# A change to a kernel

A Trainium2 kernel in raw Bass. Each change is traced through the code before it is run; then its result is given, and at the end why.

## The inputs

From the reference program:

~~~python
D_MODEL = 1024
BATCH = 1
SEQ = 128
DEPTH = 1
DEC_BATCH = 1
DEC_SEQ = 1024
PAST_LEN = 128
GRID_W = 64
MLA_HEADS = 8
QK_NOPE = 64
QK_ROPE = 32
V_DIM = 64
Q_LORA = 384
KV_LORA = 256
ROPE_BASE = 10000.0
Q_BLOCK = 128
HG_HEADS = 4
HG_DK = 128
HG_DV = 128
HG_WIDTH = HG_HEADS * HG_DV
HG_CHUNK = 16
D_FF = 2816
CONV_W = 3
EPS = 1e-6
IN_SPLITS = [Q_LORA, KV_LORA, QK_ROPE,
             HG_HEADS * HG_DK,
             HG_HEADS * HG_DK,
             HG_HEADS * HG_DK,
             HG_WIDTH,
             HG_WIDTH,
             D_MODEL,
             D_MODEL]
D_IN = sum(IN_SPLITS)
kernel_name = 'mla_hgrn2_convglu_prefix_diffusion_step'
_drawn_inputs = setup_inputs
def setup_inputs(seed: int = 0) -> dict:
    key = jax.random.key(seed)
    ks = iter(jax.random.split(key, 40))
    def nrm(shape, scale):
        return jax.random.normal(next(ks), shape, jnp.float32) * scale
    def gain(shape):
        return 1.0 + nrm(shape, 0.02)
    D = D_MODEL
    return {
        'x_prompt': nrm((BATCH, SEQ, D), 1.0),
        'x_sample': nrm((DEC_BATCH, DEC_SEQ, D), 1.0),
        'cache_ckv': nrm((DEC_BATCH, DEPTH, PAST_LEN, KV_LORA), 1.0),
        'cache_krope': nrm((DEC_BATCH, DEPTH, PAST_LEN, QK_ROPE), 1.0),
        'state_hgrn_fwd': nrm((DEC_BATCH, DEPTH, HG_HEADS, HG_DK, HG_DV), 0.3),
        'state_hgrn_bwd': nrm((DEC_BATCH, DEPTH, HG_HEADS, HG_DK, HG_DV), 0.3),
        'c': nrm((DEC_BATCH, D), 1.0),
        'c_ctx': nrm((D,), 1.0),
        'w_mod': nrm((DEPTH, D, 6 * D), D ** -0.5),
        'b_mod': nrm((DEPTH, 6 * D), 0.01),
        'g_mix': gain((DEPTH, D)),
        'w_in': nrm((DEPTH, D, D_IN), D ** -0.5),
        'g_q': gain((DEPTH, Q_LORA)),
        'w_uq': nrm((DEPTH, Q_LORA, MLA_HEADS * (QK_NOPE + QK_ROPE)), Q_LORA ** -0.5),
        'g_kv': gain((DEPTH, KV_LORA)),
        'w_ukv': nrm((DEPTH, KV_LORA, MLA_HEADS * (QK_NOPE + V_DIM)), KV_LORA ** -0.5),
        'w_mla_o': nrm((DEPTH, MLA_HEADS * V_DIM, D), (MLA_HEADS * V_DIM) ** -0.5),
        'lb_param': nrm((DEPTH + 1, 2, HG_HEADS * HG_DK), 0.5),
        'g_hg': gain((DEPTH, HG_WIDTH)),
        'w_hg_o': nrm((DEPTH, HG_WIDTH, D), HG_WIDTH ** -0.5),
        'w_out': nrm((DEPTH, D, D), D ** -0.5),
        'g_ffn': gain((DEPTH, D)),
        'w_ffn_in': nrm((DEPTH, D, 2 * D_FF), D ** -0.5),
        'conv_w': nrm((DEPTH, CONV_W, D_FF), CONV_W ** -0.5),
        'conv_b': nrm((DEPTH, D_FF), 0.01),
        'w_ffn_out': nrm((DEPTH, D_FF, D), D_FF ** -0.5),
        'g_final': gain((D,)),
    }
def setup_inputs(seed=0):
    import zlib
    import numpy as np
    out = dict(_drawn_inputs(seed))
    spreads = {}
    factors = {'cache_ckv': 8.0,
     'cache_krope': 8.0,
     'state_hgrn_fwd': 49.656,
     'state_hgrn_bwd': 49.599,
     'b_mod': 3.693,
     'g_mix': 3.286,
     'g_q': 8.0,
     'g_kv': 8.585,
     'g_hg': 8.0,
     'g_ffn': 4.082,
     'conv_b': 36.405,
     'g_final': 7.73}
    for name, (base, spread) in spreads.items():
        noise = np.random.default_rng([zlib.crc32(name.encode()), seed]).standard_normal(out[name].shape)
        drawn = base * np.exp(spread * noise) if base else spread * noise
        out[name] = jnp.asarray(drawn.astype(out[name].dtype))
    for name, factor in factors.items():
        out[name] = (out[name] * factor).astype(out[name].dtype)
    return out
~~~

## The kernel

This version passes the check below. Parts that the changes do not touch are left out, as marked.

~~~python
import numpy as np
import concourse.bass as bass
from concourse import mybir
from contextlib import ExitStack
F32 = mybir.dt.float32
F32R = mybir.dt.float32r
I32 = mybir.dt.int32
ACT = mybir.ActivationFunctionType
ALU = mybir.AluOpType
AX = mybir.AxisListType
P = 128
D = 1024
# ... lines 13 to 16 left out
CH, NCH = 384, 3
# ... lines 18 to 44 left out
class Arena:
    def __init__(self, nc, offset):
        self.nc, self.at = nc, offset
    def __call__(self, name, shape, dtype=F32):
        size = int(np.prod(shape[1:])) * 4
        t = self.nc.alloc_sbuf_tensor_at(name, list(shape), dtype, offset=self.at)
        self.at += (size + 31) // 32 * 32
        return t
class Signals:
    def __init__(self, nc, ctx, prefix):
        self.nc, self.prefix, self.all = nc, prefix, []
        ctx.callback(self.clear)
    def __call__(self, name):
        self.all.append(self.nc.alloc_semaphore(f"{self.prefix}_{name}"))
        return self.all[-1]
    def clear(self):
        self.nc.clear_and_free_semaphores(self.all)
        self.nc.all_engine_barrier()
def tok3(t):
    return t.rearrange("p (j c) -> p j c", j=NCH)
class WeightStream:
    def __init__(self, nc, arena, sems, tag):
        self.nc = nc
        self.raw = [arena(f"{tag}_w_raw{s}", [P, KD, P]) for s in range(2)]
        self.hi = [arena(f"{tag}_w_hi{s}", [P, KD, P], F32R) for s in range(2)]
        self.lo = [arena(f"{tag}_w_lo{s}", [P, KD, P], F32R) for s in range(2)]
        self.loaded = [sems(f"w_loaded{s}") for s in range(2)]
        self.hi_ready = sems("w_hi_ready")
        self.lo_ready = sems("w_lo_ready")
        self.used = sems("w_used")
    def load(self, sp, c, s, pairs, free=True):
# ... lines 76 to 90 left out
def gemm_chunk(pe, psum, w_hi, w_lo, x_hi, x_lo, kts, before=None):
    last = None
    n, total = 0, 3 * len(kts)
    for (wk, xk) in kts:
        if before:
            before(xk)
        for w, x in ((w_hi, x_hi), (w_hi, x_lo), (w_lo, x_hi)):
            for j in range(NCH):
                last = pe.matmul(psum[:, j, 0:CH], w(wk), x(xk)[:, j * CH:(j + 1) * CH],
# ... lines 100 to 102 left out
ROWS = slice(0, NCH * BLOCK)
class Norm:
    def __init__(self, arena, sems, tag, cst, kts, width, rb=None):
        self.cst, self.kts, self.width = cst, kts, width
        self.sq = [arena(f"{tag}_sq{i}", [P, NT]) for i in range(2)]
        self.acc = arena(f"{tag}_acc", [P, NT])
        self.stat = arena(f"{tag}_stat", [P, CH])
        self.rb = arena(f"{tag}_rb", [P, NT]) if rb is None else rb
        self.sq_ready = sems(f"{tag}_sq_ready")
        self.acc_ready = sems(f"{tag}_acc_ready")
        self.sums_ready = sems(f"{tag}_sums_ready")
        self.std_ready = sems(f"{tag}_std_ready")
        self.rstd_ready = sems(f"{tag}_rstd_ready")
        self.rbp_ready = sems(f"{tag}_rbp_ready")
        self.rb_ready = sems(f"{tag}_rb_ready")
# ... lines 118 to 128 left out
    def pe_sums(self, pe, psum):
        pe.wait_ge(self.acc_ready, self.kts - 1)
        for g in range(NCH):
            last = pe.matmul(psum[BLOCK * g:BLOCK * (g + 1), 0:CH], self.cst.ones[:, 0:BLOCK], self.acc[:, g * CH:(g + 1) * CH],
                             start=True, stop=True)
        last.then_inc(self.sums_ready, 1)
    def act_std(self, act, psum):
        act.wait_ge(self.sums_ready, 1)
        act.activation(self.stat[ROWS, :], psum[ROWS, 0:CH], ACT.Sqrt, scale=1.0 / self.width,
# ... lines 138 to 141 left out
    def pe_broadcast(self, pe, psum3):
        pe.wait_ge(self.rstd_ready, 1)
        for g in range(NCH):
            row = slice(BLOCK * g, BLOCK * g + 1)
            last = pe.matmul(psum3[:, g, 0:CH], self.cst.ones[row, :], self.stat[row, :], start=True, stop=True)
        last.then_inc(self.rbp_ready, 1)
    def act_broadcast(self, act, psum3):
        act.wait_ge(self.rbp_ready, 1)
        act.activation(tok3(self.rb[:, :]), psum3[:, 0:NCH, 0:CH], ACT.Copy).then_inc(self.rb_ready, 1)
class Constants:
    def __init__(self, arena):
        self.ident = arena("ident", [P, P])
        self.ones = arena("ones", [P, P])
        self.eps = arena("eps", [P, 8])
        self.cols_a = arena("cols_a", [P, NA])
        self.cols_b = arena("cols_b", [P, NB])
        self.mod = arena("mod", [P, 48, 2])
        self.gain_mix = arena("gain_mix", [P, KD, 2])
        self.gain_ffn = arena("gain_ffn", [P, KD, 2])
        self.lb = arena("lb", [P, 8])
        self.lb1 = arena("lb1", [P, 8])
# ... lines 163 to 172 left out
class LowRank:
    def __init__(self, nc, offset):
        keep = Arena(nc, offset)
        self.q_at = offset
        self.qn_hi, self.qn_lo = keep("qn_hi", [P, 3, NT], F32R), keep("qn_lo", [P, 3, NT], F32R)
        self.c_hi, self.c_lo = keep("ckv_hi", [P, 2, NK], F32R), keep("ckv_lo", [P, 2, NK], F32R)
        self.k_at = keep.at
        self.k_hi = [keep(f"k_hi{e}", [P, NK], F32R) for e in range(2)]
        self.k_lo = [keep(f"k_lo{e}", [P, NK], F32R) for e in range(2)]
        self.rope = keep("rope", [P, NT])
        self.end = keep.at
        self.pqkv = keep("pqkv", [P, 5, NT])
        self.rb_q = Arena(nc, keep.at)("rb_q", [P, NT])
        self.pkr, self.key = keep("pkr", [P, NT]), keep("key", [P, NK])
        self.out_ckv, self.out_kr = keep("out_ckv", [P, KVL]), keep("out_kr", [P, ROPE])
        self.sig_at = keep.at
H_STREAMS = (("f", 1), ("b", 2), ("v", 3), ("q", 0), ("o", 4))
GATE_CHUNKS = 2 * KD
LOW_CHUNKS = (("kv", 0), ("kv", 1), ("kr", 0), ("pq", 0), ("pq", 1), ("pq", 2))
def chunk_order():
    heads = [[(kind, h) for kind, _ in H_STREAMS] for h in range(HH)]
    gates = [("g", n) for n in range(GATE_CHUNKS)]
    order = list(heads[0])
    for h in range(1, HH):
        order += [gates[h - 1]] + heads[h]
    return tuple(order + gates[3:9] + list(LOW_CHUNKS) + gates[9:])
CHUNKS = chunk_order()
TOTAL = len(CHUNKS)
SLOTS = NCH * TOTAL
BY_DVE_KINDS = ("q", "o", "kv", "kr", "pq")
HG_PHASE, HG_FIRST = 18, 15
LOW_FIRST = NCH * CHUNKS.index(LOW_CHUNKS[0])
MOD_SLOTS = (6, 7, 8, 9, 10, 11, 12, 13)
MODS = len(MOD_SLOTS)
def slot_kind(s):
    return CHUNKS[s // NCH][0]
def sigmoid_uses():
    table, users, n = {}, [], 0
    dma = [0] * SIG_RING
    for s in range(SLOTS):
        if slot_kind(s) in ("q", "o", "g"):
            u = len(users)
            before = users[u - SIG_RING] if u >= SIG_RING else None
            if slot_kind(s) == "g":
                dma[u % SIG_RING] += 1
            table[s] = (u, before, dma[u % SIG_RING])
            users.append(s)
    return table
SIG_RING = 3
SIG_USE = sigmoid_uses()
def freed_counts():
    table, act, dve = [], 0, 0
    for s in range(SLOTS):
        if slot_kind(s) in BY_DVE_KINDS:
            dve += 1
            table.append(("dve", dve))
        elif slot_kind(s) == "g":
            table.append(("sigmoid", SIG_USE[s][0] + 1))
# ... lines 231 to 235 left out
def schedule():
    at = {s: [] for s in range(SLOTS)}
# ... lines 238 to 281 left out
def sibling_view(t, first, n, b):
    base = t[:, 0, first:first + n]
    return bass.AP(base.tensor, base.offset, [base.ap[0], [2 * b, n // (2 * b)], [NT + b, 2], [1, b]])
def halves(t, plane, g, b):
    v = t[:, plane, g * CH:(g + 1) * CH].rearrange("p (n h b) -> p n h b", h=2, b=b)
    return v[:, :, 0, :], v[:, :, 1, :]
def block_totals(t, plane, g, b):
    n = CH // (2 * b)
    v = t[:, plane, 2 * n * g:2 * n * (g + 1)].rearrange("p (n h) -> p n h", h=2)
    return [v[:, :, h].unsqueeze(2).to_broadcast([P, n, b]) for h in range(2)]
QUARTERS = 4
QW = D // QUARTERS
QK = KD // QUARTERS
TAKEN_BY_ACT = (5, 11, 17)
# ... lines 296 to 302 stand in the diff
        first = Arena(nc, base)
        x_rows = [first(f"x_rows{t}", [P, D]) for t in range(TILES)]
        assert first.at <= base + KD * NT * 4
        first = Arena(nc, base + KD * NT * 4)
# ... lines 307 to 310 left out
        assert first.at <= base + 2 * KD * NT * 4
        first = Arena(nc, upper)
# ... lines 313 to 316 left out
        last = Arena(nc, low.sig_at - 2 * NT * 4 - KD * 32 * 4)
        cc = last("cc", [P, KD, 32])
        y = [last(f"a1_y{i}", [P, NT]) for i in range(2)]
        early = Arena(nc, upper)
# ... lines 321 to 337 left out
        orow = Arena(nc, rows_at)("ostat", [P, CH])
        lbt = early("lbt", [P, 24])
        assert early.at <= low.sig_at - 2 * NT * 4 - KD * 32 * 4
        over = Arena(nc, early_end)
        w_mod = [over(f"s2_w_mod{i}", [P, KD, 512]) for i in range(2)]
        w2_hi = Arena(nc, early_end - NT * 4)("w_chunk2_hi", [P, KD, P], F32R)
        w2_lo = over("w_chunk2_lo", [P, KD, P], F32R)
        assert first_end <= over.at - KD * P * 4 and over.at <= w_mod_end
        k_tok = Arena(nc, early_end)("k_tok", [P, 2, TILES, P])
        osq = kd
        sigt = [Arena(nc, low.sig_at + i * CH * 4)(f"sig{i}", [P, CH]) for i in range(SIG_RING)]
        pqkv, pkr, key, rope = low.pqkv, low.pkr, low.key, low.rope
        norm_kv = Norm(Arena(nc, low.q_at), sems, "nkv", cst, 2, KVL)
        norm_q = Norm(Arena(nc, low.q_at), sems, "nq", cst, 3, QL, low.rb_q)
        small = Arena(nc, low.q_at + 5 * NT * 4)
        ckv_rows, kr_rows = small("ckv_rows", [P, KVL]), small("kr_rows", [P, 96])
        ckv_t = small("ckv_t", [P, 2, PAST])
# ... lines 355 to 361 stand in the diff
        cc_clear, silu_ready, cc_ready, lb_exp, lb_step = sems("cc_clear"), sems("silu_ready"), sems("cc_ready"), sems("lb_exp"), sems("lb_step")
        x_loaded, sq_done, x_std, x_rstd = [sems(f"x_loaded{t}") for t in range(TILES)], sems("x_sq"), sems("x_std"), sems("x_rstd")
        xs_ready, xt_ps = sems("x_scaling_ready"), sems("x_transposed")
        xt_dve, xt_act = sems("x_t_by_dve"), sems("x_t_by_act")
# ... lines 366 to 391 left out
        def bank(n, width=CH):
            return psum[:, n, 0:width]
        def slot_bank(s):
            c, j = divmod(s, NCH)
            return bank(NCH + j if c == 1 else j)
# ... lines 397 to 405 left out
        def columns(c):
            kind, n = CHUNKS[c]
# ... lines 408 to 422 left out
        with nc.Block() as block:
            @block.sync
            def _(sp):
                def load(c):
                    s = c % 2
                    if CHUNKS[c][0] == "kr":
# ... lines 429 to 434 left out
                        sp.wait_ge(mod_ps, n - 1)
                    sp.dma_start(w_mod[n % 2][:, :, :], io["w_mod"][:, (4 + n) * 512:(5 + n) * 512]
                                 .rearrange("(k p) n -> p k n", p=P)).then_inc(wm_loaded[n % 2], 16)
                def store_gate(s):
# ... lines 439 to 444 stand in the diff
                def item(kind, h):
                    if kind == "L" and h == 0:
                        sp.wait_ge(mod_ps, MODS)
                    if kind == "L":
# ... lines 449 to 462 left out
                    if kind == "up_load":
                        sp.wait_ge(q_split_done, 1)
                        sp.wait_ge(ckv_out_t, 1)
                        sp.dma_start(up.raw[:, :, :], io["w_ukv"].rearrange("(k p) n -> p k n", p=P)).then_inc(up_loaded, 16)
# ... lines 467 to 484 left out
                for s in range(SLOTS):
                    c, j = divmod(s, NCH)
# ... lines 487 to 494 left out
                    if s > 0 and slot_kind(s - 1) == "g":
# ... lines 496 to 505 left out
                    if s == LOW_FIRST + 16:
                        sp.wait_ge(outs, 1)
                        sp.dma_start(io["new_krope"], out_kr[:, :]).then_inc(stored, 16)
# ... lines 509 to 516 stand in the diff
                sp.wait_ge(stored, 32)
            @block.tensor
            def _(pe):
                def product(s, k, n):
                    c, j = divmod(s, NCH)
                    wx, hx = ((0, h_hi), (0, h_lo), (1, h_hi))[n]
                    return pe.matmul(slot_bank(s), weights(c)[wx][:, k, :], hx[:, k, j * CH:(j + 1) * CH],
# ... lines 524 to 564 left out
                def first_chunks(k):
# ... lines 566 to 568 left out
                    for c in range(2):
                        if k == 0:
                            pe.wait_ge(w.lo_ready, c + 1)
                        for n in range(3):
                            for j in range(NCH):
                                last = product(NCH * c + j, k, n)
# ... lines 575 to 578 left out
                def bank_product(s):
                    c, j = divmod(s, NCH)
                    pe.wait_ge(w.lo_ready, c + 1)
                    freed(pe, s - NCH if c > 2 else s - 2 * NCH)
# ... lines 583 to 596 left out
                def mod_columns(n):
                    pe.wait_ge(mod_row, n + 1)
                    if n == 0:
                        freed(pe, 2 * NCH - 1)
# ... lines 601 to 606 left out
                def item(kind, h, lv):
# ... lines 608 to 611 left out
                    if kind == "T":
# ... lines 613 to 616 left out
                        pe.wait_ge(by_act, FREED[NCH * CHUNKS.index(("v", h)) + NCH - 1][1])
# ... lines 618 to 623 left out
                    if kind == "L":
                        for g in range(3):
                            n = 3 * lv + g
                            if lv == 0:
                                if g == 0:
                                    pe.wait_ge(kd_ready, h + 1)
                                    pe.wait_ge(f_step, 3 * h + 3)
                                    pe.wait_ge(by_dve, FREED[NCH * CHUNKS.index(("q", h)) + NCH - 1][1])
# ... lines 632 to 716 left out
                    if kind == "S":
                        pe.wait_ge(osq_ready, 3 * h + 3)
                        for g in range(NCH):
                            last = pe.matmul(psum[BLOCK * g:BLOCK * (g + 1), S_BANK, 0:CH], cst.ones[:, 0:BLOCK],
                                             osq[:, g * CH:(g + 1) * CH], start=True, stop=True)
                        last.then_inc(s_ps, 1)
                    if kind == "R":
                        pe.wait_ge(rstd_ready, h + 1)
                        pe.wait_ge(gated_ready, 3 * h + 3)
                        for g in range(NCH):
                            row = slice(BLOCK * g, BLOCK * g + 1)
                            last = pe.matmul(psum[:, rb_bank(g), 0:CH], cst.ones[row, :], orow[row, :], start=True, stop=True)
# ... lines 729 to 761 left out
                for s in range(SLOTS):
                    if s >= 2 * NCH:
# ... lines 764 to 767 left out
            def _(act):
                def split(c):
# ... lines 770 to 777 left out
                    if CHUNKS[c][0] == "kr":
# ... lines 779 to 783 left out
                def evict(s):
                    c, j = divmod(s, NCH)
                    kind, h = CHUNKS[c]
                    cols = slice(j * CH, (j + 1) * CH)
# ... lines 788 to 799 left out
                    else:
                        u, before, stores = SIG_USE[s]
                        if before is not None:
                            if slot_kind(before) == "g":
                                act.wait_ge(g_stored[u % SIG_RING], 16 * (stores - (kind == "g")))
                            else:
                                freed(act, before)
                        act.activation(sigt[u % SIG_RING][:, :], bank(j), ACT.Sigmoid).then_inc(sig_done, 1)
                def item(kind, h, lv):
# ... lines 809 to 813 left out
                    if kind == "K":
# ... lines 815 to 821 left out
                        for g in range(3):
# ... lines 823 to 826 left out
                            act.activation(k_level[lv % 2][:, g * CH:(g + 1) * CH].rearrange("p (n h b) -> p n h b", h=2, b=b),
                                           sibling_view(kk, g * CH, CH, b), ACT.Copy).then_inc(kl_ready, 1)
# ... lines 829 to 843 left out
                    if kind == "O":
                        for g in range(3):
                            act.wait_ge(o_ps, 3 * h + g + 1)
                            act.activation(osq[:, g * CH:(g + 1) * CH], bank(o_bank(g)), ACT.Square).then_inc(osq_ready, 1)
                    if kind == "S":
# ... lines 849 to 851 left out
                        act.activation(orow[ROWS, :], psum[ROWS, S_BANK, 0:CH], ACT.Sqrt, scale=1.0 / DK,
# ... lines 853 to 861 left out
                    if kind == "cache":
                        act.wait_ge(cache_copied, 1)
                        act.activation(low.c_hi[:, :, TL:KEY_CTX], ckv_t[:, :, :], ACT.Copy).then_inc(cache_hi, 1)
                    if kind == "kv_apply":
                        for k in range(2):
                            act.wait_ge(y_ready, k + 1)
                            for dst, a, b in places(k, low.c_hi):
                                last = act.activation(dst, pqkv[:, 3 + k, a:b], ACT.Copy)
                            last.then_inc(y_hi, 1)
                    if kind == "key":
                        act.wait_ge(key_ready, 1)
                        act.activation(low.k_hi[0][r, :], key[r, :], ACT.Copy)
                        act.activation(low.k_hi[1][r, :], key[r, :], ACT.Copy).then_inc(key_hi, 1)
# ... lines 875 to 884 left out
                    if kind == "q_apply":
                        for k in range(3):
                            act.wait_ge(y_ready, 2 + k + 1)
                            act.activation(low.qn_hi[:, k, :], pqkv[:, k, :], ACT.Copy).then_inc(y_hi, 1)
                    if kind == "up_split":
                        act.wait_ge(up_loaded, 16)
                        up.split_hi(act).then_inc(up_hi_ready, 1)
# ... lines 892 to 907 left out
                def split_h(k):
# ... lines 909 to 911 left out
                    act.activation(h_hi[:, k, :], y[k % 2][:, :], ACT.Copy).then_inc(h_hi_ready, 1)
# ... lines 913 to 946 left out
            def _(pool):
                def item(kind, h, lv):
# ... lines 949 to 953 left out
                    if kind == "K":
# ... lines 955 to 965 left out
                        for g in range(3):
# ... lines 967 to 969 left out
                            lower, _ = halves(kk, 0, g, b)
                            _, of_upper = block_totals(tot[lv - 1], 0, g, b)
                            pool.tensor_tensor(lower, lower, of_upper, ALU.mult)
                            _, upper = halves(kk, 1, g, b)
                            of_lower, _ = block_totals(tot[lv - 1], 1, g, b)
                            pool.tensor_tensor(upper, upper, of_lower, ALU.mult).then_inc(k_upd, 1)
# ... lines 976 to 1011 left out
            def _(dve):
                def evict(s):
# ... lines 1014 to 1016 left out
                    if kind == "q":
                        u, _, _ = SIG_USE[s]
# ... lines 1019 to 1021 left out
                        dve.tensor_tensor(q[:, cols], bank(j), sigt[u % SIG_RING][:, :], ALU.mult).then_inc(by_dve, 1)
                    elif kind == "o":
                        u, _, _ = SIG_USE[s]
# ... lines 1025 to 1029 left out
                        dve.scalar_tensor_tensor(gate[h % 2][:, cols], bank(j), cst.a("g_hg", h), sigt[u % SIG_RING][:, :],
# ... lines 1031 to 1037 left out
                    elif kind == "kr":
                        dve.wait_ge(b_ps, s + 1)
                        dve.tensor_copy(pkr[64:128, cols], psum[64:128, j, 0:CH]).then_inc(by_dve, 1)
                def item(kind, h, lv):
                    if kind == "F":
# ... lines 1043 to 1045 left out
                        dve.wait_ge(by_act, FREED[NCH * CHUNKS.index(("b", h)) + NCH - 1][1])
# ... lines 1047 to 1054 left out
                    if kind == "Q":
# ... lines 1056 to 1058 left out
                        dve.wait_ge(by_dve, FREED[NCH * CHUNKS.index(("q", h)) + NCH - 1][1])
# ... lines 1060 to 1062 left out
                    if kind == "L":
# ... lines 1064 to 1068 left out
                        for g in range(3):
# ... lines 1070 to 1080 left out
                            lower, _ = halves(qd, 0, g, b)
                            _, of_upper = block_totals(tot[lv - 1], 1, g, b)
                            dve.tensor_tensor(lower, lower, of_upper, ALU.mult)
                            _, upper = halves(qd, 1, g, b)
                            of_lower, _ = block_totals(tot[lv - 1], 0, g, b)
                            dve.tensor_tensor(upper, upper, of_lower, ALU.mult).then_inc(q_upd, 1)
# ... lines 1087 to 1110 left out
                    if kind == "O":
                        for g in range(3):
                            cols = slice(g * CH, (g + 1) * CH)
                            dve.wait_ge(osq_ready, 3 * h + g + 1)
                            if g == 0:
                                dve.wait_ge(by_dve, FREED[NCH * CHUNKS.index(("o", h)) + NCH - 1][1])
# ... lines 1117 to 1121 left out
                    if kind == "R":
                        dve.wait_ge(gated_ready, 3 * h + 3)
                        dve.wait_ge(rb_ps, h + 1)
                        for g in range(3):
                            cols = slice(g * CH, (g + 1) * CH)
# ... lines 1127 to 1152 left out
                    if kind == "key":
                        dve.wait_ge(key_hi, 1)
                        for b in range(2):
                            dve.tensor_tensor(low.k_lo[b][r, :], key[r, :], low.k_hi[b][r, :], ALU.subtract)
# ... lines 1157 to 1216 left out
                def split_h(k):
                    dve.wait_ge(h_hi_ready, k + 1)
                    dve.tensor_tensor(h_lo[:, k, :], y[k % 2][:, :], h_hi[:, k, :], ALU.subtract).then_inc(h_lo_ready, 1)
# ... lines 1220 to 1243 left out
                for s in range(SLOTS):
# ... lines 1245 to 1291 left out
class HeadTops:
    def __init__(self, sems, low, cst, q_hi, tops, maxima, mx_hi, mx_lo, banks, order):
        self.low, self.cst, self.banks = low, cst, banks
        self.q_hi, self.tops, self.maxima, self.mx_hi, self.mx_lo = q_hi, tops, maxima, mx_hi, mx_lo
        self.order = order
        self.at = {item: n for n, item in enumerate(order)}
        self.full, self.taken = sems("tops_full"), sems("tops_taken")
        self.max_step, self.mx_hi_ready, self.mx_lo_ready = sems("max_step"), sems("mx_hi_ready"), sems("mx_lo_ready")
    def pe(self, pe, h, kind, u):
# ... lines 1301 to 1303 left out
        ps, low, q = self.banks[n % 2], self.low, self.q_hi[h % 2]
        k = low.k_hi[h % 2]
# ... lines 1306 to 1348 left out
class UpWeights:
    def __init__(self, nc, offset):
        arena = Arena(nc, offset)
        self.raw = arena("ukv_raw", [P, 2, D])
        self.k_hi, self.k_lo = arena("uk_hi", [P, 2, 512], F32R), arena("uk_lo", [P, 2, 512], F32R)
        self.v_hi, self.v_lo = arena("uv_hi", [P, 2, 512], F32R), arena("uv_lo", [P, 2, 512], F32R)
        self.end = arena.at
# ... lines 1356 to 1365 left out
class MergeHome:
    def __init__(self, nc, below, upper, end):
        kb = KD // 2
        late = Arena(nc, below)
        self.y = [late(f"merge_y{i}", [P, NT]) for i in range(2)]
        self.den = [late(f"o_den{i}", [P, NT]) for i in range(2)]
        self.wo_raw = [late("wo_raw_m0", [P, D])]
        self.den9, self.rden9 = late("den9_last", [P, TILES]), late("rden9_last", [P, TILES])
        assert late.at <= upper
        here = Arena(nc, upper)
        self.rows = [here(f"o_rows{i}", [P, NT]) for i in range(2)]
        self.w_raw = [here(f"s6_w_raw{s}", [P, kb, P]) for s in range(2)]
        self.w_hi = [here(f"s6_w_hi{s}", [P, kb, P], F32R) for s in range(2)]
        self.w_lo = [here(f"s6_w_lo{s}", [P, kb, P], F32R) for s in range(2)]
        self.gates = [here(f"merge_gates{i}", [P, NT]) for i in range(2)]
        self.ready_end = here.at
        mla_hi, mla_lo = here("mla_hi", [P, kb, NT], F32R), here("mla_lo", [P, kb, NT], F32R)
        self.wo_raw.append(here("wo_raw_m1", [P, D]))
        assert here.at <= end
        last = Arena(nc, end)
        self.x_hi = [last("hg_hi", [P, kb, NT], F32R), mla_hi]
        self.x_lo = [last("hg_lo", [P, kb, NT], F32R), mla_lo]
        assert last.at <= HIGH
        top = Arena(nc, HIGH - 32 - kb * 2 * D * 4)
        self.wo_hi = [top(f"wo_hi{k}", [P, D], F32R) for k in range(kb)]
        self.wo_lo = [top(f"wo_lo{k}", [P, D], F32R) for k in range(kb)]
        self.top = HIGH - 32 - kb * 2 * D * 4
def stage_attention(nc, io, cst, sems, psum, lower, more, low, up, home):
    sems.prefix = "s4"
    X_HEAD = 3
    x_loaded, x_hi_ready, x_lo_ready = [sems(f"x_loaded{i}") for i in range(2)], sems("x_hi_ready"), sems("x_lo_ready")
    w_loaded, w_hi_ready, w_lo_ready, g_loaded = sems("w_loaded"), sems("w_hi_ready"), sems("w_lo_ready"), sems("g_loaded")
    assert home.ready_end <= low.k_at
    vst_hi = [more(f"vst_hi{i}", [P, 512], F32R) for i in range(3)]
    vst_lo = [more(f"vst_lo{i}", [P, 512], F32R) for i in range(3)]
    v_uses = [len(range(i, 10, V_RING)) for i in range(V_RING)]
    q_at = lower.at
    q_hi = [lower(f"q_hi{e}", [P, NT], F32R) for e in range(2)]
    q_lo = [lower(f"q_lo{e}", [P, NT], F32R) for e in range(2)]
    qf = lower("qf", [P, NT])
    v_hi, v_lo = [None, None], [None, None]
    v_hi[0], v_lo[0] = lower("v_hi0", [P, 10, P], F32R), lower("v_lo0", [P, 10, P], F32R)
    tops, maxima = lower("att_tops", [P, 8, 3]), lower("att_maxima", [P, TILES])
    mx_hi, mx_lo = lower("mx_hi", [P, P], F32R), lower("mx_lo", [P, P], F32R)
    den9, rden9 = [lower(f"den9_{i}", [P, TILES]) for i in range(2)], [lower(f"rden9_{i}", [P, TILES]) for i in range(2)]
    qst = [Arena(nc, lower.at + i * NT * 4)(f"qst{i}", [P, NT]) for i in range(2)]
    v_hi[1], v_lo[1] = lower("v_hi1", [P, 10, P], F32R), lower("v_lo1", [P, 10, P], F32R)
    b_only = Arena(nc, lower.at)
    prob = [lower(f"prob{i}", [P, TL]) for i in range(2)]
    p_hi = [lower(f"p_hi{i}", [P, TL], F32R) for i in range(P_RING)]
    p_lo = [lower(f"p_lo{i}", [P, TL], F32R) for i in range(P_RING)]
    o_raw = [lower(f"o_raw{i}", [P, NT]) for i in range(2)]
# ... lines 1418 to 1424 left out
    assert max(b_only.at, raw_home.at) <= lower.at
# ... lines 1426 to 1433 left out
    top = HeadTops(sems, low, cst, q_hi, tops, maxima, mx_hi, mx_lo, ps_m, tops_order)
# ... lines 1435 to 1447 left out
    def cut(kind, u):
        if kind == "k":
            return ((0, 512), (512, TL), (TL, NK))[u]
        if kind == "q":
            return u * CH, (u + 1) * CH
# ... lines 1453 to 1456 left out
    def lo_of(h, k):
        if k in POOL_LO:
            return lo_pool, len(POOL_LO) * h + POOL_LO.index(k) + 1
        return lo_dve, (10 - len(POOL_LO)) * h + k - sum(x < k for x in POOL_LO) + 1
    def walk(unit, item):
# ... lines 1462 to 1480 left out
        for h in range(HEADS):
            for kind, u in HEAD_ITEMS:
# ... lines 1483 to 1494 left out
                elif kind == "S" and u >= 10:
                    if h < HEADS - 1:
                        item("S", u - 10, h + 1)
                else:
                    item(kind, u, h)
    def sync(sp):
        sp.dma_start(uq_raw[:, :, :], io["w_uq"].rearrange("(k p) n -> p k n", p=P)).then_inc(uq_loaded, 16)
        def unit(kind, x, u):
            n = B_AT[kind, x, u]
            if kind == "k" and u == 2:
                sp.wait_ge(u_dve, n + 1)
                for name, src in (("k_hi", kst_hi), ("k_lo", kst_lo)):
                    sp.dma_start(io[name][x * P:(x + 1) * P, :], src[x % 2][:, :].bitcast(F32)).then_inc(k_stored[x % 2], 16)
# ... lines 1508 to 1512 left out
        def load_k(h):
# ... lines 1514 to 1517 left out
            for dst, name in ((low.k_hi, "k_hi"), (low.k_lo, "k_lo")):
# ... lines 1519 to 1536 left out
        def item(kind, u, h):
# ... lines 1538 to 1546 left out
            if kind == "O":
                store(h)
# ... lines 1549 to 1566 left out
        def load_merge(k):
            if k == 0:
                sp.wait_ge(u_full, len(B_UNITS))
            if k < KD // 2:
                if k >= 2:
                    sp.wait_ge(x_lo_ready, k - 1)
                sp.dma_start(home.rows[k % 2][:, :], io["o_hg"][k * P:(k + 1) * P, :]).then_inc(x_loaded[k % 2], 16)
                return
            w = io["w_hg_o"].rearrange("(k p) n -> p k n", p=P)
            for c in range(2):
                sp.dma_start(home.w_raw[c][:, :, :], w[:, :, c * P:(c + 1) * P]).then_inc(w_loaded, 16)
            for c in range(2):
                sp.dma_start(home.gates[c][:, :], io["gates"][(KD + c) * P:(KD + c + 1) * P, :]).then_inc(g_loaded, 16)
        def store(h):
            sp.wait_ge(o_read, 2 * h + 2)
            sp.dma_start(io["o_mla"][h * P:(h + 1) * P, :], o_raw[h % 2][:, :]).then_inc(o_stored[h % 2], 16)
        walk(unit, item)
    def tensor(pe):
        def unit(kind, x, u):
# ... lines 1586 to 1591 left out
            if kind == "k":
                cols = slice(x * P, (x + 1) * P)
                pairs = [(w[:, k, cols], c[:, k, a:z]) for k in range(2)
                         for w, c in ((up.k_hi, low.c_hi), (up.k_hi, low.c_lo), (up.k_lo, low.c_hi))]
            if kind == "v":
                rows = slice(x * P, (x + 1) * P)
                pairs = [(c[:, k, rows], w[:, k, :]) for k in range(2)
                         for c, w in ((low.c_hi, up.v_hi), (low.c_lo, up.v_hi), (low.c_hi, up.v_lo))]
            if kind == "q":
# ... lines 1601 to 1603 left out
                pairs = [(w[:, k, cols], q[:, k, a:z]) for k in range(3)
                         for w, q in ((uq_hi, low.qn_hi), (uq_hi, low.qn_lo), (uq_lo, low.qn_hi))]
# ... lines 1606 to 1608 left out
        def item(kind, u, h):
# ... lines 1610 to 1617 left out
            if kind == "S":
# ... lines 1619 to 1627 left out
                parts = ((low.k_hi, q_hi), (low.k_hi, q_lo), (low.k_lo, q_hi))
# ... lines 1629 to 1665 left out
    def scalar(act):
# ... lines 1667 to 1709 left out
        def item(kind, u, h):
            e = h % 2
            if kind == "F" and u < 4:
                ones = cst.ones[96:97, :].unsqueeze(1).to_broadcast([1, NK // P, P])
                row = (low.k_hi, low.k_lo)[u % 2][u // 2][96:97, :].rearrange("p (t n) -> p t n", n=P)
# ... lines 1715 to 1744 left out
            if kind == "X" and u < KD // 2:
# ... lines 1746 to 1749 left out
                act.activation(home.x_hi[0][:, u, :], home.rows[u % 2][:, :], ACT.Copy).then_inc(x_hi_ready, 1)
            if kind == "X" and u == KD // 2:
                act.wait_ge(w_loaded, 32)
                for c in range(2):
                    act.activation(home.w_hi[c][:, :, :], home.w_raw[c][:, :, :], ACT.Copy).then_inc(w_hi_ready, 1)
# ... lines 1755 to 1768 left out
    def vector(dve):
        r = slice(64, 96)
        def unit(kind, x, u):
# ... lines 1772 to 1786 left out
            if kind == "q":
# ... lines 1788 to 1792 left out
                dve.tensor_tensor(qst[x % 2][r, a:z], ring(n)[r, 0:z - a], low.rope[r, a:z], ALU.mult).then_inc(rope_part, 1)
                dve.tensor_tensor(part[r, a:z], ring(n)[96:128, 0:z - a], low.rope[96:128, a:z], ALU.mult).then_inc(u_dve, 1)
# ... lines 1795 to 1808 left out
    def gpsimd(pool):
# ... lines 1810 to 1833 left out
        def item(kind, u, h):
# ... lines 1835 to 1843 left out
            if kind == "X" and u < KD // 2:
                pool.wait_ge(x_hi_ready, u + 1)
                pool.tensor_tensor(home.x_lo[0][:, u, :], home.rows[u % 2][:, :], home.x_hi[0][:, u, :],
                                   ALU.subtract).then_inc(x_lo_ready, 1)
            if kind == "X" and u == KD // 2:
                for c in range(2):
                    pool.wait_ge(w_hi_ready, c + 1)
                    pool.tensor_tensor(home.w_lo[c][:, :, :], home.w_raw[c][:, :, :], home.w_hi[c][:, :, :],
# ... lines 1852 to 1859 left out
    links = {"x_lo": x_lo_ready, "w_lo": w_lo_ready, "gates": g_loaded, "o_read": o_read, "o_stored": o_stored, "den_stored": den_stored}
    return (sync, tensor, scalar, vector, gpsimd), links
def stage_merge(nc, io, cst, sems, psum, home, m_hi, m_lo, partial, att):
    sems.prefix = "s6"
    KB = KD // 2
    x_hi, x_lo, w_raw, w_hi, w_lo = home.x_hi, home.x_lo, home.w_raw, home.w_hi, home.w_lo
    rows, den, gates, y = home.rows, home.den, home.gates, home.y
    wo_loaded, wo_hi_ready, wo_lo_ready = [sems(f"wo_loaded{i}") for i in range(2)], sems("wo_hi_ready"), sems("wo_lo_ready")
    psum = [psum[:, 4 * i:4 * i + 4, :] for i in range(2)]
# ... lines 1869 to 1877 left out
    def sync(sp):
# ... lines 1879 to 1885 left out
        def load_gate(c):
# ... lines 1887 to 1889 left out
            sp.dma_start(gates[c % 2][:, :], io["gates"][at:at + P, :]).then_inc(g_loaded[c % 2], 16)
# ... lines 1891 to 1901 left out
        def load_wo(k):
            if k >= 2:
                sp.wait_ge(wo_lo_ready, k - 1)
            sp.dma_start(home.wo_raw[k % 2][:, :], io["w_out"][k * P:(k + 1) * P, :]).then_inc(wo_loaded[k % 2], 16)
# ... lines 1906 to 1912 left out
        sp.dma_start(home.den9[:, :], io["o_mla"][at:at + 1, :].rearrange("o (p n) -> (o p) n", n=TILES)).then_inc(last_loaded, 16)
# ... lines 1914 to 1929 left out
    def scalar(act):
# ... lines 1931 to 1937 left out
        def split_wo(k):
            act.wait_ge(wo_loaded[k % 2], 16 * (k // 2 + 1))
            act.wait_ge(bank_ps, 3 * KD)
            act.activation(home.wo_hi[k][:, :], home.wo_raw[k % 2][:, :], ACT.Copy).then_inc(wo_hi_ready, 1)
# ... lines 1942 to 1991 left out
    def vector(dve):
# ... lines 1993 to 1999 left out
        def split_wo(k):
            dve.wait_ge(wo_hi_ready, k + 1)
            dve.tensor_tensor(home.wo_lo[k][:, :], home.wo_raw[k % 2][:, :], home.wo_hi[k][:, :], ALU.subtract).then_inc(wo_lo_ready, 1)
        def gate_chunk(c):
# ... lines 2004 to 2008 left out
            for j in range(NCH):
# ... lines 2010 to 2012 left out
                dve.tensor_tensor(dst, psum[c % 2][:, j, 0:CH], gates[c % 2][:, cols], ALU.mult).then_inc(gated, 1)
# ... lines 2014 to 2016 left out
        dve.wait_ge(att["gates"], 32)
        dve.wait_ge(last_loaded, 16)
        dve.reciprocal(home.rden9[:, :], home.den9[:, :]).then_inc(last_inverse, 1)
# ... lines 2020 to 2061 left out
def stage_out_ffn(nc, io, cst, sems, psum, base, m_hi, m_lo, h_hi, h_lo, home, merge):
    sems.prefix = "s8"
# ... lines 2064 to 2195 left out
    x_ready = {(n, b): sems(f"extra_loaded{n}_{b}") for n in range(3) for b in range(2)}
# ... lines 2197 to 2376 left out
    def scalar(act):
# ... lines 2378 to 2398 left out
        def h_split(t):
            act.wait_ge(t_ready, t + 1)
            act.activation(h_hi[:, :, t * P:(t + 1) * P], y[t % 2][:, :, :], ACT.Copy).then_inc(h_hi_ready, 1)
# ... lines 2402 to 2680 left out
    def vector(dve):
# ... lines 2682 to 2733 left out
        def h_split(t):
            dve.wait_ge(h_hi_ready, t + 1)
            dve.tensor_tensor(h_lo[:, :, t * P:(t + 1) * P], y[t % 2][:, :, :], h_hi[:, :, t * P:(t + 1) * P],
# ... lines 2737 to 2902 left out
            end_gate(t)
            end_add(t)
            if t > TILES - PASS_TILES:
                end_scale(t - 1)
# ... lines 2907 to 2912 stand in the diff
    base = persistent.at
    half = 2 * KD * NT * 4
    upper = base + half + 6 * KD * P * 4
    low = LowRank(nc, upper)
    up = UpWeights(nc, low.end)
# ... lines 2918 to 2924 stand in the diff
    m_hi, m_lo = mix("m_hi", [P, KD, NT], F32R), mix("m_lo", [P, KD, NT], F32R)
    partial = Arena(nc, base + half // 2)("merge_partial", [P, KD, NT])
    again = Arena(nc, base)
# ... lines 2928 to 2933 stand in the diff
        (merge_sync, merge_tensor, merge_scalar, merge_vector, merge_gpsimd), merge_links = stage_merge(nc, io, cst, sems, psum, home, m_hi, m_lo, partial, att_links)
        out_sync, out_tensor, out_scalar, out_vector, out_gpsimd = stage_out_ffn(nc, io, cst, sems, psum, base, m_hi, m_lo, h2_hi, h2_lo, home, merge_links)
# ... lines 2936 to 2941 stand in the diff
            @block.tensor
            def _(pe):
                att_tensor(pe)
                merge_tensor(pe)
                out_tensor(pe)
            @block.scalar
            def _(act):
                att_scalar(act)
# ... lines 2950 to 2952 left out
            def _(dve):
                att_vector(dve)
# ... lines 2955 to 2957 left out
            def _(pool):
                att_gpsimd(pool)
# ... lines 2960 to 2988 left out
def layout(inputs):
# ... lines 2990 to 3001 left out
    for name, spec in (("rows_a", ROWS_A), ("rows_b", ROWS_B)):
        arrays[name] = np.concatenate([arrays[n] for n, _ in spec])
# ... lines 3004 to 3008 left out
def build(nc, arrays):
    io = {}
    for name, a in arrays.items():
        io[name] = nc.dram_tensor(f"in_{name}", a.shape, mybir.dt.from_np(a.dtype), kind="ExternalInput").ap()
    for name, shape in OUTPUTS:
        flat = (int(np.prod(shape[:-1])), shape[-1])
        io[name] = nc.dram_tensor(f"out_{name}", flat, F32, kind="ExternalOutput").ap()
    for name, rows, cols in (("gates", GATE_CHUNKS * P, NT), ("o_mla", HEADS * P, NT), ("o_hg", HH * DK, NT),
                             ("x1", NT, D), ("rows", 4, D), ("extra", 6 * P, TILES * (KD // 2) * (P // 2)), ("u", DFF, NT), ("q", HEADS * QH, NT), ("mx", 2 * HEADS, NT), ("rden", HEADS, NT)):
        io[name] = nc.dram_tensor(f"scratch_{name}", (rows, cols), F32, kind=SCRATCH).ap()
    for name, rows, cols in (("k_hi", HEADS * VD, NK), ("k_lo", HEADS * VD, NK), ("v_hi", HEADS * P, 10 * VD), ("v_lo", HEADS * P, 10 * VD)):
        io[name] = nc.dram_tensor(f"scratch_{name}", (rows, cols), F32, kind=SCRATCH).ap()
# ... lines 3021 to 3031 left out
~~~

## The check

Each version is built for the chip and then run in the instruction-level simulator with its race detector on. The run must end, and the outputs must be finite and agree with the reference within bounds. A version can fail by a data race, a semaphore race, a deadlock, NaN or inf, wrong values, a read of memory that it has not written, or a refusal by the build. The simulator fills memory that was never written with NaN and refuses most reads of bytes that still belong to an earlier tile.

## Change 1, to the kernel above

~~~diff
--- before.py
+++ after.py
@@ -296,7 +296,7 @@
 def takes(n):
     act = sum(x <= n for x in TAKEN_BY_ACT)
     return ("act", act) if n in TAKEN_BY_ACT else ("dve", n + 1 - act)
-def stage_project(nc, io, cst, base, upper, h_hi, h_lo, low, up):
+def stage_project(nc, io, cst, base, upper, h_hi, h_lo, low, up, g_stored):
     with ExitStack() as ctx:
         sems = Signals(nc, ctx, "s2")
         w = WeightStream(nc, Arena(nc, base + 2 * KD * NT * 4), sems, "s2")
@@ -355,7 +355,6 @@
         out_ckv, out_kr = low.out_ckv, low.out_kr
         psum = ctx.enter_context(nc.psum_tensor("s2_psum", [P, 8, 512], F32))
         b_ps, by_act, by_dve, sig_done = sems("bank_product"), sems("evicted_act"), sems("evicted_dve"), sems("sigmoid_done")
-        g_stored = [sems(f"gate_stored{i}") for i in range(SIG_RING)]
         rot_ready = sems("rot_ready")
         sel_step, wm_loaded = sems("sel_step"), [sems(f"wm_loaded{i}") for i in range(2)]
         consts_loaded, ones_set, vec_t, vec_cols = sems("consts_loaded"), sems("ones_set"), sems("vec_transposed"), sems("vec_columns")
@@ -439,6 +438,8 @@
                     _, n = CHUNKS[s // NCH]
                     u, _, _ = SIG_USE[s]
                     j = s % NCH
+                    if s == SLOTS - 1:
+                        return
                     sp.wait_ge(sig_done, u + 1)
                     sp.dma_start(io["gates"][n * P:(n + 1) * P, j * CH:(j + 1) * CH],
                                  sigt[u % SIG_RING][:, :]).then_inc(g_stored[u % SIG_RING], 16)
@@ -509,8 +510,6 @@
                         sp.wait_ge(outs, 2)
                         sp.dma_start(io["new_ckv"], out_ckv[:, :]).then_inc(stored, 16)
                 store_gate(SLOTS - 1)
-                for i in range(SIG_RING):
-                    sp.wait_ge(g_stored[i], 16 * sum(slot_kind(s) == "g" and SIG_USE[s][0] % SIG_RING == i for s in SIG_USE))
                 sp.wait_ge(ctx_stored, 32 * HH)
                 sp.wait_ge(o_stored, 16 * HH)
                 sp.wait_ge(rows_out, 64)
@@ -2907,6 +2906,20 @@
         end_scale(TILES - 1)
     return sync, tensor, scalar, vector, gpsimd
 LOW, HIGH = 16512, 229376
+class LastGate:
+    def __init__(self, nc, io, sig_at, g_stored):
+        self.io, self.g_stored = io, g_stored
+        self.sig = [Arena(nc, sig_at + i * CH * 4)(f"sig_again{i}", [P, CH]) for i in range(SIG_RING)]
+    def store(self, sp):
+        s = SLOTS - 1
+        _, n = CHUNKS[s // NCH]
+        u, _, _ = SIG_USE[s]
+        j = s % NCH
+        sp.dma_start(self.io["gates"][n * P:(n + 1) * P, j * CH:(j + 1) * CH],
+                     self.sig[u % SIG_RING][:, :]).then_inc(self.g_stored[u % SIG_RING], 16)
+    def wait(self, sp):
+        for i in range(SIG_RING):
+            sp.wait_ge(self.g_stored[i], 16 * sum(slot_kind(s) == "g" and SIG_USE[s][0] % SIG_RING == i for s in SIG_USE))
 def program(nc, io):
     persistent = Arena(nc, LOW)
     cst = Constants(persistent)
@@ -2918,7 +2931,9 @@
     assert low.sig_at + SIG_RING * CH * 4 <= HIGH and up.end <= low.sig_at
     arena = Arena(nc, base)
     h_hi, h_lo = arena("h_hi", [P, KD, NT], F32R), arena("h_lo", [P, KD, NT], F32R)
-    stage_project(nc, io, cst, base, upper, h_hi, h_lo, low, up)
+    g_stored = [nc.alloc_semaphore(f"gate_stored{i}") for i in range(SIG_RING)]
+    stage_project(nc, io, cst, base, upper, h_hi, h_lo, low, up, g_stored)
+    last_gate = LastGate(nc, io, low.sig_at, g_stored)
     lower, more = Arena(nc, base), Arena(nc, up.end)
     home = MergeHome(nc, base + half, upper, low.end)
     mix = Arena(nc, base)
@@ -2928,6 +2943,7 @@
     h2_hi, h2_lo = again("h2_hi", [P, KD, NT], F32R), again("h2_lo", [P, KD, NT], F32R)
     with ExitStack() as ctx:
         sems = Signals(nc, ctx, "s4")
+        sems.all += g_stored
         psum = ctx.enter_context(nc.psum_tensor("late_psum", [P, 8, 512], F32))
         (att_sync, att_tensor, att_scalar, att_vector, att_gpsimd), att_links = stage_attention(nc, io, cst, sems, psum, lower, more, low, up, home)
         assert lower.at <= upper and more.at <= HIGH
@@ -2936,6 +2952,8 @@
         with nc.Block() as block:
             @block.sync
             def _(sp):
+                last_gate.store(sp)
+                last_gate.wait(sp)
                 att_sync(sp)
                 merge_sync(sp)
                 out_sync(sp)
~~~

### Trace

1. Hunks in order.
- `stage_project` takes `g_stored` as an argument.
- The local creation of the three `gate_stored` semaphores goes.
- `store_gate` returns early for `s == SLOTS - 1`, so its `sig_done` wait and its DMA go.
- The three final `g_stored` waits of SP in the first block go.
- `LastGate` adds three names `sig_again0..2` at `low.sig_at`, a store and a wait.
- `program` allocates `g_stored` and builds `LastGate`.
- `sems.all += g_stored` places the clear at the end of the second context.
- SP of the second block runs `last_gate.store`, then `last_gate.wait`, then `att_sync`.

2. Slot arithmetic. Sigmoid users are the kinds q, o and g: 4 + 4 + 16 = 24 chunks, 72 slots, u = 0..71. `order + gates[3:9] + LOW_CHUNKS + gates[9:]` ends in gate 15, so the last slot has j = 2, u = 71 and ring place 71 % 3 = 2. Slots SLOTS-3 and SLOTS-2 have u = 69 and 70, places 0 and 1. `LastGate.store` recomputes n = 15, j = 2 and u % 3 = 2, with the same DRAM rows 1920..2047 and columns 768..1151. Source and destination match the removed DMA.

3. Is `g_stored` counted right across two blocks? The first block gives 16 per gate store except the last; the second block gives the last 16 on place 2. There are 48 gate slots. The wait counts all g slots by residue, the last included, so the total is reached exactly and there is no deadlock. Could a wait be met by a mixture of increments? In the first block ACT waits `g_stored[u % SIG_RING], 16 * (stores - (kind == "g"))` before it overwrites a place, so at most one store per semaphore is in flight. The final waits ask for every increment. The DMA rule of the Trainium skill's DMA page, that only the full count means that data landed, is kept. This closes.

4. Are the semaphores cleared while in use? `Signals.clear` of s2 handles only `self.all`, and `g_stored` is no longer in it. Stores u = 69 and 70 may therefore raise their semaphores across the boundary without meeting a clear. In the second context `g_stored` joins `sems.all`, cleared after SP has waited for all of it. Allocation happens before stage_project, so s2 names cannot receive the same numbers while they live. Three semaphores more live in the late context than before. The total there cannot be formed, against the 256 on the core, of which some are reserved.

5. Who orders the sigmoid of u = 71 before the new DMA? The removed `sp.wait_ge(sig_done, u + 1)` did it. Now ACT writes place 2 with `.then_inc(sig_done, 1)` and SP reads it in the next block. Between them stand the end of the block, the clear and `self.nc.all_engine_barrier()`. The barrier's body is not printed. The old structure has other cross-engine handoffs there: `up.k_hi` comes from `up.split_hi(act)` in the first block and is read by PE in the second, with no semaphore of the first block surviving. The PSUM page of the Trainium skill says that a standalone barrier needs a drain to prove completion. A clear before the printed barrier also needs the block's own end to have met all engines, or every ACT, PE and DVE wait of s2 would be exposed. The structure thus makes the boundary an ordering one for engine work.

6. The last `sig_done` increment now has no waiter. Is it ordered with the clear of `sig_done`? The increment is attached to an ACT instruction, and step 5's end of block comes before the clear. The increment of an SP DMA would be another matter, since such a DMA is not an engine's work. The removed SP waits for DMA completions covered only `g_stored`, which is not cleared there. The other DMA completions keep their waits: `ctx_stored`, `o_stored`, `rows_out`, `stored`. This closes under step 5.

7. Are the bytes of `sig_again2` written? The address is `sig_at + 2 * CH * 4`, shape [128, 384], identical to `sigt[2]`. Allocating other names over live bytes is used already: `home.rows` starts at `upper`, where `low.qn_hi` lives, and `low.qn_hi` is read afterwards. The name alone does not destroy data. The DMA operand is SBUF fp32 over 128 partitions, source and destination of equal shape, legal on SP.

8. Who overwrites the signal ring in the second block while stores still read it? NT = 1152, so NT*4 = 4608, and NK = 1280, so NK*4 = 5120. From `low.end`: pqkv 23040, pkr 4608, key 5120, out_ckv 1024, out_kr 128, hence `sig_at = low.end + 33920`. `UpWeights` takes 8192 + 4 * 4096 = 24576, hence `up.end = low.end + 24576`. Relative to `up.end` the places are 9344..10880, 10880..12416 and 12416..13952.
`more` begins at `up.end`: `vst_hi` 0..6144, `vst_lo` 6144..12288. So `vst_lo[1]` (8192..10240) overlaps place 0, and `vst_lo[2]` (10240..12288) overlaps places 0 and 1. Place 2, the one read by the new store, begins 128 bytes past `vst_lo[2]`. Whether a further `more` buffer lies there is in left-out lines.

9. The stores of places 0 and 1 were issued in the first block and may be in flight at the boundary, since a barrier of engines does not wait for DMAs of SP. SP waits for them at the head of the second block, but ACT, DVE and Pool do not. Can a `vst_lo[1]` write come before that wait is ordered? Paths from SP: `uq_loaded` follows the wait in SP's program, so any engine past a wait on it is safe. `kst` has two places by `src[x % 2]`, with stores to `io["k_hi"]` issued by SP, so the third k group x = 2 must wait for `k_stored[0]`, again after the SP wait. Rows `HEADS * VD` = 512 give x = 0..3, so a third group exists.
If v units follow the k groups or a q unit, PE's ring carries the order to `vst_lo`. If v units 1 and 2 come first, the writes may race with the reads of places 0 and 1. `B_UNITS` and lines 1462 to 1480 are left out, so the order cannot be fixed.

10. Other late writers of the range: `hg_lo` reaches `low.end + 36864` and overlaps places 0 and 1, but its input rows are loaded by SP after `sp.wait_ge(u_full, len(B_UNITS))`, behind `last_gate.wait`. `home.wo_hi` and `wo_lo` are split from SP loads in the merge. Both close by SP program order plus the load's semaphore.

11. DRAM: `io["gates"]` is read by `home.gates` loads and `load_gate` on SP, after `last_gate.wait` has seen every gate store complete. Row 15 is therefore landed before its read.

12. Weighing. Counts, addresses, clears and DRAM order hold. The riskiest new access is the overlap of in-flight reads of places 0 and 1 with the first `vst_lo[1]` and `vst_lo[2]` writes. Its likely closing line is the SP `last_gate.wait(sp)` before `att_sync(sp)`, carried on by `uq_loaded` or by `k_stored` for the third k group. The printed lines show no path that certainly breaks. The forecast is a pass, with a data race as the main alternative.

Verdict before the run: it passes the check (chance of passing: 62 in 100).

### Result

The version read memory that it had not written, or went out of bounds.

~~~text
RuntimeError: Attempt to read data for sbuf tensor sig_again2_8450 (id: 120) accessed memory that's potentially conflicting with
  - sig2_148 (line 50, 
~~~

## Trying a fix

The message refuses a read through `sig_again2_8450` (id 120) because the accessed memory may conflict with `sig2_148`; the rest is cut after "line 50,". In the first block ACT's sigmoid for u = 71 writes place 71 % 3 = 2 through `sigt[2]`, named `sig2`. `LastGate` allocates `sig_again2` at the same `sig_at + 2 * CH * 4`, and `last_gate.store(sp)` reads it although nothing has written through that name. The bytes still belong to `sig2`. The line that allocates `self.sig` set this off; step 7 took equal addresses for enough. The late store must read through the tensor that ACT wrote. Keeping the existing list on `low`, which both places already reach, supplies it without moving an allocation. No other alias comes with the change.

~~~diff
--- before.py
+++ after.py
@@ -346,5 +346,5 @@
         k_tok = Arena(nc, early_end)("k_tok", [P, 2, TILES, P])
         osq = kd
-        sigt = [Arena(nc, low.sig_at + i * CH * 4)(f"sig{i}", [P, CH]) for i in range(SIG_RING)]
+        sigt = low.sigt = [Arena(nc, low.sig_at + i * CH * 4)(f"sig{i}", [P, CH]) for i in range(SIG_RING)]
         pqkv, pkr, key, rope = low.pqkv, low.pkr, low.key, low.rope
         norm_kv = Norm(Arena(nc, low.q_at), sems, "nkv", cst, 2, KVL)
@@ -2910,5 +2910,4 @@
     def __init__(self, nc, io, sig_at, g_stored):
         self.io, self.g_stored = io, g_stored
-        self.sig = [Arena(nc, sig_at + i * CH * 4)(f"sig_again{i}", [P, CH]) for i in range(SIG_RING)]
     def store(self, sp):
         s = SLOTS - 1
@@ -2935,4 +2934,5 @@
     stage_project(nc, io, cst, base, upper, h_hi, h_lo, low, up, g_stored)
     last_gate = LastGate(nc, io, low.sig_at, g_stored)
+    last_gate.sig = low.sigt
     lower, more = Arena(nc, base), Arena(nc, up.end)
     home = MergeHome(nc, base + half, upper, low.end)
~~~

`LastGate.store` now reads `low.sigt[2]`, the tensor that ACT wrote, so the refused ownership change is gone. Addresses, semaphore counts and the space total stay as they were, and `low.sigt` is set before `last_gate.sig` takes it. The remaining risk is the one of step 9: `vst_lo[1]` or `vst_lo[2]` may be written while a store of place 0 or 1 is in flight. A left-out buffer may also lie over place 2. A pass is likelier than such a race. Chance of passing: 70 in 100.

The patched version passed the check.

The pass confirms that the late store may read through `low.sigt`. The instruction, address and bytes are those of the failing version, so the patch quiets the check and the program does the same as before (not run on a chip). It keeps the whole change. The run shows no race over step 9's overlap, but not what orders it. "No other alias comes with the change" is false: `sig_again0` and `sig_again1` came too, though nothing read them.

## Why change 1 failed

The rule that decides the case, that most reads have to go through the tensor that owns the bytes, comes from the check's text and the message, not from a skill page. Before the change `store_gate` read `sigt` itself, the tensor that ACT writes, after its wait on `sig_done`.

By the printed addresses a chip would read the same bytes that ACT wrote. It still needs the sigmoid to have completed at the block boundary, whose body is not printed, and place 2 to stay unwritten until the late store has read it, which rests on left-out lines; both versions have these needs alike. The named fault is therefore the checker's alone (not run on a chip).

The trace in hindsight. Step 7 went wrong: "The name alone does not destroy data." That holds for the memory but not for the check. Its precedent also fails: `home.rows` lies over `low.qn_hi`, but a DMA writes `home.rows` before ACT reads it. Step 7 had noted the "identical" address and the new name; asking who writes `self.sig` would have given none, since `LastGate` contains only a read of it.

Steps 8 and 9 raised a second suspicion, in-flight reads of places 0 and 1 against `vst_lo[1]` and `vst_lo[2]`. Their sums recount correctly. The patched version leaves those addresses and waits as they are and passed with the race detector on; which lines order the overlap cannot be read from the printed code. Steps 3, 4 and 11 stand by the printed lines. Step 12 inherits the error of step 7: it calls the `vst_lo` overlap the riskiest access, while the read of `sig_again2` with no write under that name was printed.

To carry over. When a read moves to a later block through a newly allocated tensor at an old address, find a write under that very handle before the read. An equal address satisfies the memory but not this simulator's ownership check.
